# A change to a kernel

A Trainium2 kernel in raw Bass. Each change is traced through the code before it is run; then its result is given, and at the end why.

## The inputs

From the reference program:

~~~python
D_MODEL = 1024
BATCH = 1
SEQ = 128
DEPTH = 2
DEC_BATCH = 1
DEC_SEQ = 256
PAST_LEN = 128
GRID_W = 64
N_RG = (DEPTH + 1) // 2
N_GLA = DEPTH // 2
N_ADA = 6
EPS = 1e-6
D_RNN = D_MODEL
CONV_W = 4
CONV_LEFT = 2
RG_BLOCKS = 16
RG_BW = D_RNN // RG_BLOCKS
RG_C = 8.0
GLA_HEADS = 4
GLA_DK = D_MODEL // 2 // GLA_HEADS
GLA_DV = D_MODEL // GLA_HEADS
GLA_QK = GLA_HEADS * GLA_DK
GLA_V = GLA_HEADS * GLA_DV
GLA_RANK = 16
GLA_TAU = 16.0
GLA_CHUNK = 64
GLA_IN = 2 * GLA_QK + 2 * GLA_V + 2 * GLA_RANK
PEER_HEADS = 8
PEER_NKEYS = 128
PEER_N = PEER_NKEYS * PEER_NKEYS
PEER_DKEY = 256
PEER_HALF = PEER_DKEY // 2
PEER_TOPK = 16
PEER_BLOCK = 128
kernel_name = 'hybrid_rglru_gla_peer_diffusion_step'
~~~

The reference program's inputs, by name, type and shape:

~~~text
x_prompt: float32 [1, 128, 1024]
x_sample: float32 [1, 256, 1024]
state_rglru: float32 [1, 1, 2, 1024]
state_gla: float32 [1, 1, 2, 4, 128, 256]
c: float32 [1, 1024]
c_ctx: float32 [1024]
norm1_g: float32 [2, 1024]
norm2_g: float32 [2, 1024]
ada_w: float32 [2, 1024, 6144]
ada_b: float32 [2, 6144]
peer_wq: float32 [2, 1024, 2048]
peer_k1: float32 [2, 8, 128, 128]
peer_k2: float32 [2, 8, 128, 128]
peer_u: float32 [2, 16384, 1024]
peer_v: float32 [2, 16384, 1024]
rg_w_in: float32 [1, 1024, 2048]
rg_conv_w: float32 [1, 4, 1024]
rg_conv_b: float32 [1, 1024]
rg_wa: float32 [1, 2, 16, 64, 64]
rg_ba: float32 [1, 2, 1024]
rg_wi: float32 [1, 2, 16, 64, 64]
rg_bi: float32 [1, 2, 1024]
rg_lambda: float32 [1, 2, 1024]
rg_w_out: float32 [1, 1024, 1024]
gla_w_in: float32 [1, 1024, 3104]
gla_w_alpha: float32 [1, 2, 16, 512]
gla_b_alpha: float32 [1, 2, 512]
gla_norm_g: float32 [1, 1024]
gla_w_out: float32 [1, 1024, 1024]
final_norm_g: float32 [1024]
~~~

## The kernel

This version passes the check below. Parts that the changes do not touch are left out, as marked.

~~~python
from contextlib import ExitStack
import concourse.bass as bass
from concourse import mybir
P = 128
D = 1024
C = D // P
TP, TS = 128, 256
T = TP + TS
NT = T // P
DEPTH = 2
NMOD = 6
GRID_W = 64
# ... lines 13 to 15 left out
SW = 256
# ... lines 17 to 20 left out
HEADS, DK, DV = 4, 128, 256
CH = 64
# ... lines 23 to 25 left out
PH, NK, TOPK = 8, 128, 16
NEXP = NK * NK
NB = NT * PH
RS, DS = 10, 8
HALF = P // 2
PARTS = [range(4 * i, 4 * i + 4) for i in range(4)]
# ... lines 32 to 48 left out
for _j in range(4):
    SEQ += [("rg_in", _j)] + [("ada", next(_ada)) for _ in range(4)]
SEQ += [("ada", next(_ada)) for _ in range(8)]
for _j in range(4, 8):
    SEQ += [("rg_in", _j)] + [("ada", next(_ada)) for _ in range(4)]
SEQ += [("rg_out", _j) for _j in range(4)]
PLACE = {item: k for k, item in enumerate(SEQ)}
_more = PLACE["rg_out", 0]
SLOT = [k % (SLABS + 2) if k < _more else (k - _more) % SLABS for k in range(len(SEQ))]
TURN = [SLOT[:k].count(SLOT[k]) for k in range(len(SEQ))]
BEFORE = [max([i for i in range(k) if SLOT[i] == SLOT[k]], default=None) for k in range(len(SEQ))]
LAST_IN = {slot: max(k for k in range(_more) if SLOT[k] == slot) for slot in (SLABS, SLABS + 1)}
WIDTH, TILES, FIRST = (TP, TS), (1, 2), (0, 1)
CHUNKS = ((((0,), (1,)), 2), (((0, 1, 2), (3, 2, 1)), 4))
BASE = (4 * PH, 4 * NB)
# ... lines 64 to 96 stand in the diff
             "la_mm": 8, "la_ev": 8, "la_ln": 1, "z_mm": 1, "z_ev": 1, "bc_ready": 2, "dd_ready": 2, "gla_e": 5,
             "kst_ready": 2, "kin_ready": 2, "qin_ready": 2, "v_mm": 4, "v_ev": 4, "kt_mm": 2, "kt_ev": 2, "att_mm": 1,
             "att_ev": 1, "u_mm": 16, "gla_state": 16, "o_mm": 8, "o_ev": 16, "oss_mm": 4, "o_sd": 4, "o_rstd": 4,
             "g_mm": 8, "g_ev": 8, "og_ready": 4, "out_mm": 8, "out_ev": 8, "rt_mm": 2, "rt_ev": 2}
def use_kind(name):
    return name.rstrip("0123456789.")
def done_after(s, n):
# ... lines 104 to 109 stand in the diff
        self.due = next(steps, None)
    def run(self, slot):
        while self.due is not None and self.due <= slot:
# ... lines 113 to 115 left out
        self.eng, self.sem, self.n = eng, sem, 0
# ... lines 117 to 124 left out
def build(nc, x_t, pos_t, vecs, ident_d, mask_d, iota_d, keys_t, ada_w, peer_wq, peer_uv, rg_w_in,
          rg_wa, rg_wi, rg_w_out, gla_w_in, gla_w_z, w_alpha, state_gla, gla_w_out, y_t, st_rg, st_gla):
    ctx = ExitStack()
    with ctx:
# ... lines 129 to 131 left out
        def sem(name):
            if name not in sems:
                sems[name] = ctx.enter_context(nc.semaphore(name))
            return sems[name]
# ... lines 136 to 179 left out
        row = [arena[:, 2 * i * D:2 * (i + 1) * D] for i in range(RS)]
# ... lines 181 to 195 left out
        la = [area[:, C * TP:C * TP + 1024], xtok_of[1]]
# ... lines 197 to 199 left out
        qk = [p_room[:, 0:1024], slabs[:, 3 * C * SW:4 * C * SW]]
        vtok = [p_room[:, 1024:2048].rearrange("p (t v) -> p t v", t=1),
                spare[:, 2048:4096].rearrange("p (t v) -> p t v", t=2)]
        kst_tok = [xtok_of[0].rearrange("p (d t f) -> p d t f", d=2, t=1),
# ... lines 204 to 212 left out
        att2 = [[a.rearrange("p (h i) -> p h i", h=HEADS) for a in two] for two in att2]
# ... lines 214 to 230 left out
        dots = [sb(f"dots{i}", [P, TOPK]) for i in range(NT)]
        gelu = [sb(f"gelu{i}", [P, TOPK]) for i in range(NT)]
        wts = [sb(f"wts{i}", [P, TOPK]) for i in range(NT)]
        psum = ctx.enter_context(nc.psum_tensor("psum", [P, 8 * 512], F32))
        bank = [psum[:, i * 512:(i + 1) * 512] for i in range(8)]
# ... lines 236 to 242 stand in the diff
        vec_in, const_in, x_in, pos_in, bd_in, mask_in = (
            sem(n) for n in ("vec_in", "const_in", "x_in", "pos_in", "bd_in", "mask_in"))
        keys_in, w_in = sem("keys_in"), [sem(f"w_in{i}") for i in range(2)]
        SEG = [(0, TP), (TP, T)]
# ... lines 247 to 253 stand in the diff
            layer, rest = divmod(b, NB)
            t, h = divmod(rest, PH)
# ... lines 256 to 258 left out
        def _(sp):
# ... lines 260 to 274 left out
            def wait_item(m):
                kind, j = ITEMS[m]
                s = int(kind[-1])
                if kind[:2] == "wq":
                    sp.wait_ge(sem(f"q_mm{s}"), 2 * (j + 1))
                elif j < 4:
                    sp.wait_ge(sem("qk_mm"), 2 * j + 2 + s * BY_PROMPT["qk_mm"])
                elif j < 8:
                    sp.wait_ge(sem("v_mm"), TILES[s] * (j - 3) + s * BY_PROMPT["v_mm"])
                elif j < 12:
                    sp.wait_ge(sem("g_mm"), 2 * (j - 8) + 2 + s * BY_PROMPT["g_mm"])
                else:
                    sp.wait_ge(sem("out_mm"), 2 * (j - 12) + 2 + s * BY_PROMPT["out_mm"])
# ... lines 288 to 312 left out
            for i in range(2):
                sp.wait_ge(sem(f"st_gla_out{i}"), 16 * HEADS)
        @block.gpsimd
        def _(pool):
# ... lines 317 to 332 left out
        def _(act):
# ... lines 334 to 345 left out
            for kind, w in enumerate((rg_wa, rg_wi)):
                for d in range(2):
                    for half in range(2):
                        act.dma_start(bd[64 * half:64 * half + 64, 2 * d + kind, :, 64 * half:64 * half + 64],
                                      w[0, d].rearrange("(c two) i j -> two i c j", two=2)[half]).then_inc(bd_in, 16)
            link(act.activation(lamv[:, 0, :], vec[:, V_LAM:V_LAM + 2 * C], ACT.Abs))
            act.activation(lamv[:, 1, :], lamv[:, 0, :], ACT.Exp, scale=-1.0).then_inc(sem("lam_exp"), 1)
            def rows(group):
                act.wait_ge(sem("ada_used"), 8 * (group + 1))
                if group:
                    act.wait_ge(sem("ada_cols"), group)
                act.activation(ada_rows, bank[5 + group % 3], ACT.Copy).then_inc(sem("ada_rows"), 1)
# ... lines 358 to 408 left out
            def query(h, half, t0=0):
                act.wait_ge(sem("q_mm0"), 2 * h + half + 1)
                act.activation(qT[half][:, t0 * P:T], bank[6 + half][:, t0 * P:T], ACT.Copy).then_inc(sem("q_ev0"), 1)
            def scores(h, half, t0=0):
                act.wait_ge(sem("s_mm0"), 2 * h + half + 1)
                if t0 == 0:
                    act.activation(score[0][:, h, half, 0, :], bank[6 + half][:, 0:NK], ACT.Copy)
                act.activation(score[1][:, h, half, :, :],
                               bank[6 + half][:, NK:NT * NK].rearrange("p (t k) -> p t k", k=NK), ACT.Copy
# ... lines 418 to 422 left out
            def tile_sum(k):
                act.wait_ge(row_free, PH * (k + 1) * TOPK)
                act.wait_ge(sem("tile_mm"), k)
                if k in (0, NT):
                    act.wait_ge(sem("q_ev0" if k == 0 else "og_ready"), 2 * PH if k == 0 else 2 * HEADS)
                for i in range(2):
                    act.activation(total[:, i, :], acc[i], ACT.Copy).then_inc(sem("acc_ev"), 1)
            def gla(s):
                n, at, g0 = WIDTH[s], BASE[s], USE_AT[s]
                def gs(name):
                    return sem(name)
                def past(name):
                    return s * BY_PROMPT[name]
# ... lines 436 to 442 stand in the diff
                def norm_rest(i):
                    act.wait_ge(gs("gss_ready"), i - 1 + past("gss_ready"))
                    act.activation(sd[:, 0:n], use_bank(s, f"ss{i}")[:, 0:n], ACT.Sqrt, scale=1.0 / D,
                                   bias=vec[:, V_EPS:V_EPS + 1]).then_inc(gs("gsd_ready"), 1)
                def modulate_part(i):
                    part = i - 2
                    for c in range(C):
                        if c % 2 == 0:
                            act.wait_ge(gs("gxn_ready"), 4 * part + c // 2 + 1 + past("gxn_ready"))
                        act.activation(hseg[s][:, c, :], hseg[s][:, c, :], ACT.Identity,
                                       scale=gs_of[1][:, part, c, s:s + 1],
                                       bias=mods_of[1][:, 3 * part * C + c, s:s + 1]).then_inc(gs("gh_ready"), 1)
                def qk_copy(i):
                    act.wait_ge(gs("qk_mm"), i + 1 + past("qk_mm"))
# ... lines 457 to 463 stand in the diff
                    h, t = divmod(i, TILES[s])
                    act.wait_ge(gs("v_mm"), i + 1 + past("v_mm"))
                    act.activation(vtok[s][:, t, h * DV:(h + 1) * DV], use_bank(s, f"v{i}")[:, 0:DV], ACT.Copy
# ... lines 467 to 474 stand in the diff
                        act.dma_start(state[1][h % 2][:, d, 3 * d, :], state_gla[d, h]).then_inc(sem(f"s0_in{h % 2}"), 16)
                def final(h):
                    act.wait_ge(gs("gla_state"), 4 * (h + 1) + past("gla_state"))
                    for d in range(2):
# ... lines 479 to 492 stand in the diff
                        act.activation(oT[s][:, 2 * h + i, :], use_bank(s, f"o{h}.{i}")[:, 0:n], ACT.Copy
                                       ).then_inc(gs("o_ev"), 1)
                def head_deviation(h):
# ... lines 496 to 498 left out
                    act.activation(sd[:, 0:n], use_bank(s, f"oss{h}")[:, 0:n], ACT.Sqrt, scale=1.0 / DV,
# ... lines 500 to 502 left out
                if s:
                    act.wait_ge(sem("s_mm1"), 2 * PH)
                    act.wait_ge(sem("oss_mm"), HEADS)
# ... lines 506 to 510 left out
                yield at + 3
                modulate_part(2)
# ... lines 513 to 536 stand in the diff
                act.activation(la[s], bc[s], ACT.Exp, scale=1.0 / TAU).then_inc(gs("gla_e"), 1)
                act.activation(kin[s], bc[s], ACT.Exp, scale=-1.0 / TAU).then_inc(gs("gla_e"), 1)
# ... lines 539 to 541 left out
                for d in range(2):
                    last = CH - 1 if d == 0 else 0
# ... lines 544 to 602 stand in the diff
                                   ).then_inc(gs("rt_ev"), 1)
# ... lines 604 to 615 stand in the diff
                                       bank[6 + half][:, 0:n].rearrange("p (t k) -> p t k", k=NK), ACT.Copy
                                       ).then_inc(sem("s_ev" + q), 1)
# ... lines 618 to 621 left out
            def peer():
# ... lines 623 to 625 left out
                for g in range(6):
                    act.wait_ge(sem("xt_mm"), g + 1)
                    act.activation(xtok[:, g * 512:(g + 1) * 512], bank[4 + g % 2], ACT.Copy).then_inc(sem("xt_ev"), 1)
# ... lines 629 to 637 left out
                for b in range(NBLK):
                    r = b % NT
                    for i, part in enumerate(PARTS):
                        p = slice(part[0], part[-1] + 1)
                        step = len(PARTS) * b + i
                        act.wait_ge(sem("dots_ready"), step + 1)
                        act.activation(gelu[r][:, p], dots[r][:, p], ACT.Gelu_apprx_tanh
                                       ).then_inc(sem("gelu_ready"), 1)
                        act.wait_ge(sem("w_ready"), step + 1)
                        for j in part:
# ... lines 648 to 650 left out
                            act.activation(diag[j % DS][:, :], ident2[:, :], ACT.Copy,
                                           scale=wts[r][:, j:j + 1]).then_inc(sem("diag_ready"), 1)
                        if i in (1, 2) and b + 2 < PH:
                            query(b + 2, i - 1)
                        elif i == 3 and b + 2 < PH:
# ... lines 656 to 666 stand in the diff
            modulate(0)
            act.wait_ge(sem("xpad_zero"), 1)
            for n in range(C):
                act.wait_ge(sem("rg_in_mm"), n + 1)
                act.activation(xpad[:, n, PAD_L:PAD_L + TP], bank[n % 4][:, 0:TP], ACT.Copy)
                act.activation(xpad[:, n, S0 + PAD_L:S0 + PAD_L + TS], bank[n % 4][:, TP:T], ACT.Copy
                               ).then_inc(sem("rg_in_ev"), 1)
            rows(1)
            for d in range(2):
                if d == 1:
                    rows(2)
                for kind, dst, col in ((0, g_a[d], V_BA), (1, g_i[d], V_BI)):
                    for c in range(C):
                        n = (2 * d + kind) * C + c
                        act.wait_ge(sem("rg_gate_mm"), n + 1)
                        act.activation(dst[:, c, :], bank[n % 4][:, 0:WX], ACT.Sigmoid,
# ... lines 683 to 711 left out
        def _(pe):
# ... lines 713 to 715 left out
            def ada_slabs(n):
                nonlocal ada_at
                for four in range(ada_at, ada_at + n, 4):
                    group = four // 8
                    out = bank[5 + group % 3]
                    if four % 8 == 0:
                        if group >= 3:
                            pe.wait_ge(sem("ada_rows"), group - 2)
# ... lines 724 to 736 left out
            def ada_columns(group):
                pe.wait_ge(sem("ada_rows"), group + 1)
# ... lines 739 to 741 left out
                else:
                    pe.wait_ge(sem("ada_mod"), group)
# ... lines 744 to 764 left out
            def routing():
                for g in range(6):
                    if g >= 2:
                        pe.wait_ge(sem("xt_ev"), g - 1)
                    for i in range(4):
                        mm = pe.transpose(bank[4 + g % 2][:, i * P:(i + 1) * P],
                                          hP[:, (g % 2) * 4 + i, (g // 2) * P:(g // 2 + 1) * P], ident[:, :])
                    mm.then_inc(sem("xt_mm"), 1)
            def wait_item(kind, j):
                m = ITEM_AT[kind, j]
                pe.wait_ge(w_in[m % 2], 16 * (m // 2 + 1))
                return w_slab[m % 2]
            def gla(s):
                n, at, nt = WIDTH[s], BASE[s], TILES[s]
                steps, ends = CHUNKS[s]
                taken = 0
                def gs(name):
                    return sem(name)
                def past(name):
                    return s * BY_PROMPT[name]
# ... lines 785 to 792 stand in the diff
                def sum_squares(i):
# ... lines 794 to 804 left out
                def q_and_k(i):
                    columns(f"qk{i}", i, i // 2, hseg[s], gs("qk_mm"))
                def decay(i):
                    if i == 0:
                        pe.wait_ge(gs("z_ev"), 1 + past("z_ev"))
                    pe.matmul(take(f"la{i}")[:, 0:n], wal[s][:, i * P:(i + 1) * P], zT[s], start=True, stop=True
                              ).then_inc(gs("la_mm"), 1)
                def values(i):
                    h, t = divmod(i, nt)
                    out, slab_ = take(f"v{i}"), wait_item(f"gla{s}", 4 + h)
                    for c in range(C):
                        mm = pe.matmul(out[:, 0:SW], hseg[s][:, c, t * P:(t + 1) * P], slab_[:, c, :],
                                       start=(c == 0), stop=(c == C - 1))
                    mm.then_inc(gs("v_mm"), 1)
                def turn_keys(i):
                    d, t = divmod(i, nt)
                    out = take(f"kt{i}")
                    pe.wait_ge(gs("kst_ready"), d + 1 + past("kst_ready"))
                    for h in range(HEADS):
                        o = (d * HEADS + h) * n + t * P
                        mm = pe.transpose(out[:, h * P:(h + 1) * P], labs[s][:, o:o + P], ident[:, :])
                    mm.then_inc(gs("kt_mm"), 1)
                def attention(t):
                    out = take(f"att{t}")
                    pe.wait_ge(gs("qin_ready"), 2 + past("qin_ready"))
                    pe.wait_ge(gs("kin_ready"), 2 + past("kin_ready"))
                    for odd in range(2):
                        for d in range(2):
                            for h in range(HEADS):
                                o = (d * HEADS + h) * n + t * P + odd * CH
                                mm = pe.matmul(out[odd * CH:(odd + 1) * CH, (4 * d + h) * CH:(4 * d + h + 1) * CH],
                                               kin[s][:, o:o + CH], la[s][:, o:o + CH], start=True, stop=True)
                    mm.then_inc(gs("att_mm"), 1)
                def updates(h):
# ... lines 839 to 845 stand in the diff
                            r = (k % 2) * CH
                            pe.matmul(take(f"u{h}.{i}")[:, 0:DV], kst_tok[s][r:r + CH, d, k // 2, h * P:(h + 1) * P],
                                      vtok[s][r:r + CH, k // 2, h * DV:(h + 1) * DV], start=True, stop=True
                                      ).then_inc(gs("u_mm"), 1)
                            i += 1
                def gate(h):
                    for i in range(2):
                        columns(f"g{h}.{i}", i, 8 + h, hseg[s], gs("g_mm"))
                def outputs(h):
                    pe.wait_ge(gs("gla_state"), n_updates(s) * (h + 1) + past("gla_state"))
                    pe.wait_ge(gs("att_ev"), nt + past("att_ev"))
# ... lines 857 to 859 left out
                    for v2 in range(2):
                        out = take(f"o{h}.{v2}")
                        vs = slice(v2 * P, (v2 + 1) * P)
                        for t in range(nt):
                            terms = [(t * P, P, vtok[s][:, t, h * DV + v2 * P:h * DV + (v2 + 1) * P], att2[s][t][:, h, :])]
                            for k in (2 * t, 2 * t + 1):
                                for d in range(2):
                                    o = (d * HEADS + h) * n + k * CH
                                    if s:
                                        terms.append((k * CH, CH, st[:, d, k, vs], la[s][:, o:o + CH]))
                                    elif k != d:
                                        terms.append((k * CH, CH, st[:, d, 0, vs], la[s][:, o:o + CH]))
                            for i, (o, width, l, r) in enumerate(terms):
                                mm = pe.matmul(out[:, o:o + width], l, r, start=(i == 0),
                                               stop=(i == len(terms) - 1), skip_group_check=True)
                        mm.then_inc(gs("o_mm"), 1)
                def head_norm(h):
                    out = take(f"oss{h}")
                    pe.wait_ge(gs("o_ev"), 4 * h + 3 + past("o_ev"))
                    for i in range(2):
                        mm = pe.matmul(out[:, 0:n], ones[:, :], osq[s][i], start=(i == 0), stop=(i == 1))
                    mm.then_inc(gs("oss_mm"), 1)
                def turn_tokens(i):
                    t, half = divmod(i, 2)
                    out = take(f"rt{i}")
# ... lines 885 to 887 left out
                yield at + 1
# ... lines 889 to 970 stand in the diff
                    for half in range(2):
                        for c in range(C):
                            mm = pe.matmul(bank[6 + half][:, 0:n], slab_[:, c, half * P:(half + 1) * P], hseg[s][:, c, :],
# ... lines 974 to 976 left out
                    for half in range(2):
                        pe.wait_ge(sem("q_ev" + q), 2 * h + half + 1)
                        o = (2 * h + half) * NK
                        for t in range(TILES[s]):
                            mm = pe.matmul(bank[6 + half][:, t * P:(t + 1) * P], qT[half][:, t * P:(t + 1) * P],
# ... lines 982 to 987 left out
            def peer():
# ... lines 989 to 1020 left out
                def clear():
                    for i in range(4):
                        pe.matmul(bank[i], zrow[0:1, :], zrow[0:1, 0:1].to_broadcast([1, 512]), start=True, stop=True,
# ... lines 1024 to 1037 left out
                def turn(k):
                    pe.wait_ge(sem("acc_ev"), 2 * (k + 1))
                    if k < DEPTH * NT - 1:
                        clear()
                    if k > 0:
# ... lines 1043 to 1049 stand in the diff
                        for i in range(2):
                            o = (c % 4) * P + HALF * i
                            mm = pe.matmul(bank[4 + c // 4][:, o:o + HALF], total[:, i, c * P:(c + 1) * P], ident2[:, :],
# ... lines 1053 to 1096 left out
            for n in range(C):
                if n >= 4:
                    pe.wait_ge(sem("rg_in_ev"), n - 3)
                project("rg_in", n, bank[n % 4][:, 0:T], hT, sem("rg_in_mm"),
# ... lines 1101 to 1118 left out
            for n in range(C, 2 * C):
# ... lines 1120 to 1123 left out
                project("rg_in", n, bank[n % 4][:, 0:T], hT, sem("rg_in_mm"))
# ... lines 1125 to 1129 left out
            for n in range(C):
# ... lines 1131 to 1134 left out
                project("rg_out", n, bank[n % 4][:, 0:T], gate_br, sem("rg_out_mm"),
# ... lines 1136 to 1144 left out
        def _(dve):
# ... lines 1146 to 1166 left out
            def modulation(group):
                dve.wait_ge(sem("ada_cols"), group + 1)
# ... lines 1169 to 1178 left out
                if group % 3 != 1:
                    part = group % 3 // 2
                    dve.wait_ge(sem("ada_mod"), group + 1)
# ... lines 1182 to 1198 left out
            def top16(two):
# ... lines 1200 to 1204 left out
                second = []
# ... lines 1206 to 1208 left out
                for m, (vals, room, v, i) in zip(second, two):
                    link.need(m)
                    last = link.mark(dve.max_index(i[:, 8:16], v[:, 8:16], room))
                return last
            def row_tops(b):
                layer, t, h = placed(b)
                s = min(t, 1)
                if layer == 0 and b >= 2:
                    dve.wait_ge(sem("s_ev0"), 2 * (min(b, PH - 1) + 1))
# ... lines 1218 to 1257 left out
            def gla(s):
                n, at, nt = WIDTH[s], BASE[s], TILES[s]
                half = HEADS * n
                parts = [slice(0, half), slice(half, 2 * half)]
                n_u = 0
                def gs(name):
                    return sem(name)
                def past(name):
                    return s * BY_PROMPT[name]
# ... lines 1267 to 1281 left out
                def mask_tile(t):
                    dve.wait_ge(gs("att_mm"), t + 1 + past("att_mm"))
                    link(dve.memset(attm[s], 0.0))
                    link(dve.copy_predicated(attm[s], mask[:, :], use_bank(s, f"att{t}")))
                    for r in (0, CH):
                        link(dve.tensor_tensor(att2[s][t][r:r + CH, :, r:r + CH],
                                               attm[s][r:r + CH, 0:256].rearrange("p (h i) -> p h i", h=HEADS),
                                               attm[s][r:r + CH, 256:512].rearrange("p (h i) -> p h i", h=HEADS), ALU.add))
                    dve.memset(flag[:, :], 0.0).then_inc(gs("att_ev"), 1)
                def states(h):
                    nonlocal n_u
                    st = state[s][h % 2]
                    if h >= 2:
                        dve.wait_ge(gs("o_mm"), 2 * (h - 1) + past("o_mm"))
# ... lines 1296 to 1298 left out
                        dve.wait_ge(sem(f"s0_in{h % 2}"), 32 * (h // 2 + 1))
                    order = (((0, 1), (1, 0)), ((0, 1, 2), (3, 2, 1)))[s]
# ... lines 1301 to 1307 stand in the diff
                                to = k + 1 if d == 0 else k - 1
                                ins = dve.scalar_tensor_tensor(st[:, d, to, :], st[:, d, k, :], g, u, ALU.mult, ALU.add)
# ... lines 1310 to 1314 left out
                            n_u += 1
                            dve.wait_ge(gs("gla_state"), n_u + past("gla_state"))
                def gated(h):
# ... lines 1318 to 1322 left out
                    for v2 in range(2):
                        c = 2 * h + v2
                        link(dve.scalar_tensor_tensor(oT[s][:, c, :], oT[s][:, c, :], vec[:, V_GNG + c:V_GNG + c + 1],
# ... lines 1326 to 1340 stand in the diff
                                       ).then_inc(gs("bc_ready"), 1)
                dve.tensor_tensor_scan(bc[s][:, 2 * half - 1:half - 1:-1], keep[:, 2 * half - 1:half - 1:-1],
                                       la[s][:, 2 * half - 1:half - 1:-1], 0.0, ALU.mult, ALU.add
                                       ).then_inc(gs("bc_ready"), 1)
                dve.wait_ge(gs("bc_ready"), 2 + past("bc_ready"))
                for d in range(2):
                    b3 = bc[s][:, parts[d]].rearrange("p (n i) -> p n i", i=CH)
                    last = CH - 1 if d == 0 else 0
                    dve.tensor_tensor(labs[s][:, parts[d]].rearrange("p (n i) -> p n i", i=CH),
                                      b3[:, :, last:last + 1].to_broadcast([P, half // CH, CH]), b3, ALU.subtract
# ... lines 1351 to 1354 left out
                qv, kv = qk[s][:, 0:half], qk[s][:, half:2 * half]
                for d in range(2):
# ... lines 1357 to 1398 stand in the diff
                add_tile(0)
                yield from gla(0)
# ... lines 1401 to 1407 left out
            def peer():
                def dot(n):
                    b, j = divmod(n, TOPK)
                    layer, t, h = placed(b)
                    r = b % NT
                    if j == 0 and layer == 1 and h == 0 and t < 2:
                        dve.wait_ge(sem("rt_ev"), 2 * TILES[t] + t * BY_PROMPT["rt_ev"])
# ... lines 1415 to 1420 left out
                def weigh(step):
                    b, i = divmod(step, len(PARTS))
                    q, r = b % 4, b % NT
                    p = slice(4 * i, 4 * i + 4)
                    dve.wait_ge(sem("gelu_ready"), step + 1)
# ... lines 1426 to 1592 left out
~~~

## The check

Each version is built for the chip and then run in the instruction-level simulator with its race detector on. The run must end, and the outputs must be finite and agree with the reference within bounds. A version can fail by a data race, a semaphore race, a deadlock, NaN or inf, wrong values, a read of memory that it has not written, or a refusal by the build. The simulator fills memory that was never written with NaN and refuses most reads of bytes that still belong to an earlier tile.

## Change 1, to the kernel above

~~~diff
--- before.py
+++ after.py
@@ -64,33 +64,36 @@
 ITEMS = ([("wq0", h) for h in range(PH)] + [("gla0", j) for j in range(16)] + [("wq1", h) for h in range(PH)]
          + [("gla1", j) for j in range(16)] + [("wq2", h) for h in range(PH)])
 ITEM_AT = {item: m for m, item in enumerate(ITEMS)}
-def v_slot(s, i):
-    return 9 + (i + 1) // 2 if s else 9 + i
+V_SLOTS = ((8, 9, 10, 11), (8, 9, 9, 10, 10, 11, 12, 13))
+QK_SLOTS = (3, 4, 5, 6, 6, 7, 7, 8)
 def n_updates(s):
     return 6 if s else 4
 def psum_uses(s):
-    at = {1: ["ss2"], 4: ["z", "qk0"], 5: ["la0", "la1", "la2", "la3", "qk1"], 6: ["la4", "la5", "la6", "la7", "qk2"],
-          7: ["qk3", "qk4"], 8: ["qk5", "qk6"], 9: ["qk7"], 10: [], 11: [], 12: [], 13: []}
-    for i in range(HEADS * TILES[s]):
-        at[v_slot(s, i)].append(f"v{i}")
-    at[12] += [f"kt{i}" for i in range(2 * TILES[s])]
-    at[13] += [f"att{i}" for i in range(TILES[s])]
+    at = {slot: [] for slot in range(1, 30)}
+    at[1], at[3] = ["ss2"], ["z"]
+    at[4], at[5] = ["la0", "la1", "la2", "la3"], ["la4", "la5", "la6", "la7"]
+    for i, slot in enumerate(QK_SLOTS):
+        at[slot].append(f"qk{i}")
+    for i, slot in enumerate(V_SLOTS[s]):
+        at[slot].append(f"v{i}")
+    at[11] += [f"kt{i}" for i in range(3 if s else 2)]
+    at[12] = ["kt3"] * s + at[12]
+    at[12] += [f"att{i}" for i in range(TILES[s])]
     u = [[f"u{h}.{i}" for i in range(n_updates(s))] for h in range(HEADS)]
     two = {k: [[f"{k}{h}.{i}" for i in range(2)] for h in range(HEADS)] for k in "go"}
-    at[14] = u[0]
-    at[15] = u[1] + two["g"][0]
-    at[16] = two["o"][0] + two["g"][1]
-    at[17] = ["oss0"] + two["o"][1] + u[2]
-    at[18] = ["oss1"] + two["g"][2] + two["o"][2] + u[3]
-    at[19] = ["oss2"] + two["g"][3] + two["o"][3]
+    at[13] += u[0]
+    at[14] = u[1] + two["g"][0]
+    at[15] = two["o"][0] + two["g"][1]
+    at[16] = u[2] + ["oss0"]
+    at[17] = two["o"][1] + u[3]
+    at[18] = ["oss1"] + two["g"][2] + two["o"][2]
+    at[19] = two["g"][3] + two["o"][3] + ["oss2"]
     at[20] = ["oss3"]
     for n in range(C):
-        at.setdefault(21 + n // 2, []).append(f"out{n}")
-    at[26] = ["ss3"]
-    at[28] = [f"rt{i}" for i in range(2 * TILES[s])]
+        at[22 + n // 2].append(f"out{n}")
+    at[27] = ["ss3"]
+    at[29] = [f"rt{i}" for i in range(2 * TILES[s])]
     return [name for slot in sorted(at) for name in at[slot]]
-USES = [psum_uses(s) for s in range(2)]
-USE_AT = [{name: n for n, name in enumerate(uses)} for uses in USES]
 DONE_BY = {"ss": "gsd_ready", "z": "z_ev", "la": "la_ev", "qk": "qk_ev", "v": "v_ev", "kt": "kt_ev", "att": "att_ev",
            "u": "gla_state", "o": "o_ev", "g": "g_ev", "oss": "o_sd", "out": "out_ev", "rt": "rt_ev"}
 BY_PROMPT = {"gsq_ready": 16, "gss_ready": 2, "gsd_ready": 2, "gxn_ready": 8, "gh_ready": 16, "qk_mm": 8, "qk_ev": 8,
@@ -104,6 +107,22 @@
     kind = use_kind(USES[s][n])
     count = sum(use_kind(name) == kind for name in USES[s][:n + 1])
     return DONE_BY[kind], (2 * count if kind == "o" else count) + s * BY_PROMPT[DONE_BY[kind]]
+IN_TWOS = ("la", "u", "g", "o", "out")
+USES = [psum_uses(s) for s in range(2)]
+USE_AT = [{name: n for n, name in enumerate(uses)} for uses in USES]
+def rooms(s):
+    place, groups = [], []
+    for n, name in enumerate(USES[s]):
+        kind = use_kind(name)
+        second = kind in IN_TWOS and sum(use_kind(other) == kind for other in USES[s][:n]) % 2
+        if second:
+            groups[-1].append(n)
+        else:
+            groups.append([n])
+        place.append((4 + (len(groups) - 1) % 4, len(groups) - 1, SW * int(second)))
+    prior = [[groups[g - 4][-1]] if g >= 4 else [] for _, g, _ in place]
+    return place, prior, [group[-1] for group in groups[-4:]]
+ROOMS = [rooms(s) for s in range(2)]
 class Slots:
     def __init__(self, steps):
         self.steps = steps
@@ -236,7 +255,8 @@
         acc = [psum[:, i * D:(i + 1) * D] for i in range(2)]
         SUMS = {0: bank[4], 1: bank[4], 2: bank[0]}
         def use_bank(s, name):
-            return bank[4 + USE_AT[s][name] % 4]
+            b, _, o = ROOMS[s][0][USE_AT[s][name]]
+            return bank[b][:, o:512]
         slab_in = [sem(f"slab_in{i}") for i in range(SLABS + 2)]
         row_in = [sem(f"row_in{i}") for i in range(RS)]
         u_used, row_free = sem("u_used"), sem("row_free")
@@ -247,7 +267,7 @@
         SELECT = {(b, 1): b + 1 for b in list(range(1, PH)) + list(range(NB + PH + 2, NB + 2 * PH))}
         SELECT.update({(b, 1): b + 2 for b in list(range(PH, NB + PH - 2)) + list(range(NB + 2 * PH, NBLK - 2))})
         SELECT.update({(PH - 1, 2): PH + 1, (NB + 2 * PH - 1, 2): NB + 2 * PH + 1,
-                       (NB + PH - 1, 2): NB + PH, (NB + PH, 2): NB + PH + 1, (NB + PH + 1, 1): NB + PH + 2})
+                       (NB + PH - 1, 3): NB + PH, (NB + PH, 2): NB + PH + 1, (NB + PH + 1, 1): NB + PH + 2})
         def chosen(b):
             return [SELECT[b, i] for i in range(4) if (b, i) in SELECT]
         def placed(b):
@@ -436,7 +456,7 @@
                 def norm_squares(i):
                     for c in range(C):
                         if i == 3:
-                            yield at + 22 + c // 2
+                            yield at + 23 + c // 2
                             act.wait_ge(gs("out_ev"), c + 1 + past("out_ev"))
                         act.activation(hseg[s][:, c, :], xT[:, c, SEG[s][0]:SEG[s][1]], ACT.Square
                                        ).then_inc(gs("gsq_ready"), 1)
@@ -457,7 +477,7 @@
                     act.activation(qk[s][:, i * n:(i + 1) * n], use_bank(s, f"qk{i}")[:, 0:n], ACT.Copy,
                                    scale=DK ** -0.5 if i < 4 else 1.0).then_inc(gs("qk_ev"), 1)
                 def la_copy(i):
-                    act.wait_ge(gs("la_mm"), i + 1 + past("la_mm"))
+                    act.wait_ge(gs("la_mm"), (i | 1) + 1 + past("la_mm"))
                     act.activation(la[s][:, i * n:(i + 1) * n], use_bank(s, f"la{i}")[:, 0:n], ACT.Identity,
                                    bias=vec[:, V_BAL + i:V_BAL + i + 1]).then_inc(gs("la_ev"), 1)
                 def v_copy(i):
@@ -467,8 +487,9 @@
                                    ).then_inc(gs("v_ev"), 1)
                 def initial(h):
                     if h < 2:
-                        act.wait_ge(gs("att_mm"), TILES[s] + past("att_mm"))
                         act.wait_ge(gs("kt_mm"), 2 * TILES[s] + past("kt_mm"))
+                        if h == 0:
+                            act.wait_ge(gs("att_mm"), TILES[s] + past("att_mm"))
                     else:
                         act.wait_ge(gs("o_mm"), 2 * (h - 1) + past("o_mm"))
                     for d in range(2):
@@ -479,14 +500,14 @@
                         act.dma_start(st_gla[d, h], state[0][h % 2][:, d, 1, :]).then_inc(sem(f"st_gla_out{h % 2}"), 16)
                 def gate(h):
                     for i in range(2):
-                        act.wait_ge(gs("g_mm"), 2 * h + i + 1 + past("g_mm"))
+                        act.wait_ge(gs("g_mm"), 2 * h + 2 + past("g_mm"))
                         if h >= 2:
                             act.wait_ge(gs("og_ready"), h - 1 + past("og_ready"))
                         act.activation(silu_g[s][h % 2][:, i, :], use_bank(s, f"g{h}.{i}")[:, 0:n], ACT.Silu
                                        ).then_inc(gs("g_ev"), 1)
                 def output(h):
                     for i in range(2):
-                        act.wait_ge(gs("o_mm"), 2 * h + i + 1 + past("o_mm"))
+                        act.wait_ge(gs("o_mm"), 2 * h + 2 + past("o_mm"))
                         if h:
                             act.wait_ge(gs("oss_mm"), h + past("oss_mm"))
                         act.activation(osq[s][i], use_bank(s, f"o{h}.{i}")[:, 0:n], ACT.Square).then_inc(gs("o_ev"), 1)
@@ -513,24 +534,23 @@
                 yield at + 4
                 act.wait_ge(gs("z_mm"), 1 + past("z_mm"))
                 act.activation(zT[s], use_bank(s, "z")[0:2 * RANK, 0:n], ACT.Copy).then_inc(gs("z_ev"), 1)
+                qk_copy(0)
                 yield at + 5
-                qk_copy(0)
                 for i in range(4):
                     la_copy(i)
+                qk_copy(1)
                 yield at + 6
-                qk_copy(1)
                 for i in range(4, 8):
                     la_copy(i)
-                yield at + 7
                 act.wait_ge(gs("la_ev"), 8 + past("la_ev"))
                 link(act.activation(labs[s], la[s], ACT.Abs))
                 link(act.activation(labs[s], labs[s], ACT.Exp, scale=-1.0))
                 act.activation(labs[s], labs[s], ACT.Ln, bias=1.0).then_inc(gs("la_ln"), 1)
                 qk_copy(2)
-                yield at + 8
+                yield at + 7
                 qk_copy(3)
                 qk_copy(4)
-                yield at + 9
+                yield at + 8
                 qk_copy(5)
                 qk_copy(6)
                 act.wait_ge(gs("bc_ready"), 2 + past("bc_ready"))
@@ -544,59 +564,58 @@
                     act.activation(gdec[:, d * HEADS * nc_:(d + 1) * HEADS * nc_],
                                    bc[s][:, d * HEADS * n:(d + 1) * HEADS * n].rearrange("p (n i) -> p n i", i=CH)[:, :, last],
                                    ACT.Exp, scale=1.0 / TAU).then_inc(gs("gla_e"), 1)
-                yield at + 10
+                yield at + 9
                 qk_copy(7)
                 done = 0
-                for slot in range(10, 14):
+                for slot in range(9, 15):
                     yield at + slot
-                    while done < HEADS * TILES[s] and (v_slot(s, done) < slot or slot == 12 and v_slot(s, done) == 12):
+                    while done < HEADS * TILES[s] and V_SLOTS[s][done] < slot:
                         v_copy(done)
                         done += 1
-                for i in range(2 * TILES[s]):
-                    act.wait_ge(gs("kt_mm"), i + 1 + past("kt_mm"))
-                    act.activation(kst_tok[s][:, i // TILES[s], i % TILES[s], :], use_bank(s, f"kt{i}"), ACT.Copy
-                                   ).then_inc(gs("kt_ev"), 1)
-                while done < HEADS * TILES[s]:
-                    v_copy(done)
-                    done += 1
-                yield at + 14
-                if s:
-                    initial(0)
-                    initial(1)
+                    if slot in (12, 13):
+                        for i in ((0, 1, 2), (3,))[slot - 12] if s else ((0, 1), ())[slot - 12]:
+                            act.wait_ge(gs("kt_mm"), i + 1 + past("kt_mm"))
+                            act.activation(kst_tok[s][:, i // TILES[s], i % TILES[s], :], use_bank(s, f"kt{i}"), ACT.Copy
+                                           ).then_inc(gs("kt_ev"), 1)
+                    if slot == 13 and s:
+                        initial(1)
+                        initial(0)
                 yield at + 15
+                if not s:
+                    final(0)
                 gate(0)
                 yield at + 16
-                if not s:
-                    final(0)
+                if s:
+                    initial(2)
+                else:
                     final(1)
                 output(0)
                 gate(1)
                 yield at + 17
-                if s:
-                    initial(2)
                 head_deviation(0)
-                output(1)
                 yield at + 18
                 if s:
                     initial(3)
+                else:
+                    final(2)
+                output(1)
+                yield at + 19
+                if not s:
+                    final(3)
                 head_deviation(1)
                 gate(2)
                 output(2)
-                yield at + 19
+                yield at + 20
                 head_deviation(2)
                 gate(3)
                 output(3)
-                if not s:
-                    final(2)
-                    final(3)
-                yield at + 20
+                yield at + 21
                 head_deviation(3)
                 yield from norm_squares(3)
-                yield at + 26
+                yield at + 28
                 norm_rest(3)
-                yield at + 27
                 modulate_part(3)
-                yield at + 28
+                yield at + 30
                 for i in range(2 * TILES[s]):
                     act.wait_ge(gs("rt_mm"), i + 1 + past("rt_mm"))
                     act.activation(xtok_of[s][:, i * 512:(i + 1) * 512], use_bank(s, f"rt{i}"), ACT.Copy
@@ -604,12 +623,12 @@
             def late_queries(s):
                 n, q = WIDTH[s], str(s + 1)
                 for h in range(PH):
-                    start = BASE[s] + (32 if s == 0 else 28) + 3 * h
+                    start = BASE[s] + (32 if s == 0 else 29) + 3 * h
                     yield start + 1
                     for half in range(2):
                         act.wait_ge(sem("q_mm" + q), 2 * h + half + 1)
                         act.activation(qT[half][:, 0:n], bank[6 + half][:, 0:n], ACT.Copy).then_inc(sem("q_ev" + q), 1)
-                    yield start + (2 if h or not s else 1)
+                    yield start + 2
                     for half in range(2):
                         act.wait_ge(sem("s_mm" + q), 2 * h + half + 1)
                         act.activation(score[s][:, h, half, :, :],
@@ -656,11 +675,12 @@
                             scores(b + 2, 0)
                         elif i == 0 and 0 < b and b + 1 < PH:
                             scores(b + 1, 1)
-                        if step % 32 == 31:
-                            tile_sum(step // 32)
+                        if step % 32 == 0 and step:
+                            tile_sum(step // 32 - 1)
                         slots.run(step)
                     for n in chosen(b):
                         exps(n)
+                tile_sum(DEPTH * NT - 1)
             squares(0)
             deviation(0)
             rows(0)
@@ -785,8 +805,8 @@
                 def take(name):
                     nonlocal taken
                     assert USES[s][taken] == name, (name, USES[s][taken])
-                    if taken >= 4:
-                        said, count = done_after(s, taken - 4)
+                    for user in ROOMS[s][1][taken]:
+                        said, count = done_after(s, user)
                         pe.wait_ge(sem(said), count)
                     taken += 1
                     return use_bank(s, name)
@@ -839,7 +859,7 @@
                     i = 0
                     if h == 0:
                         pe.wait_ge(gs("kt_ev"), 2 * nt + past("kt_ev"))
-                        pe.wait_ge(gs("v_ev"), HEADS * nt + past("v_ev"))
+                    pe.wait_ge(gs("v_ev"), nt * (h + 1) + past("v_ev"))
                     order = (((0, 1), (1, 0)), ((0, 1, 2), (3, 2, 1)))[s]
                     for d in range(2):
                         for k in order[d]:
@@ -889,82 +909,77 @@
                 pe.wait_ge(sem("added"), (1, 3)[s])
                 pe.wait_ge(sem("s_ev0" if s == 0 else "s_ev1"), 2 * PH)
                 sum_squares(2)
-                yield at + 4
+                yield at + 3
                 pe.wait_ge(sem("wz_in"), 32 * (s + 1))
                 pe.wait_ge(gs("gh_ready"), C + past("gh_ready"))
                 out = take("z")
                 for c in range(C):
                     mm = pe.matmul(out[0:2 * RANK, 0:n], wz[:, c, :], hseg[s][:, c, :], start=(c == 0), stop=(c == C - 1))
                 mm.then_inc(gs("z_mm"), 1)
-                q_and_k(0)
-                yield at + 5
-                for i in range(4):
-                    decay(i)
-                q_and_k(1)
-                yield at + 6
-                for i in range(4, 8):
-                    decay(i)
-                q_and_k(2)
-                for slot in (7, 8):
+                q_done = v_done = 0
+                for slot in range(3, 14):
                     yield at + slot
-                    q_and_k(2 * slot - 11)
-                    q_and_k(2 * slot - 10)
-                yield at + 9
-                q_and_k(7)
-                done = 0
-                for slot in (9, 10, 11, 12, 13):
-                    yield at + slot
-                    while done < HEADS * nt and v_slot(s, done) == slot:
-                        values(done)
-                        done += 1
+                    if slot in (4, 5):
+                        for i in range(4 * slot - 16, 4 * slot - 12):
+                            decay(i)
+                    if slot == 12 and s:
+                        turn_keys(3)
+                    while q_done < 8 and QK_SLOTS[q_done] == slot:
+                        q_and_k(q_done)
+                        q_done += 1
+                    while v_done < HEADS * nt and V_SLOTS[s][v_done] == slot:
+                        values(v_done)
+                        v_done += 1
+                    if slot == 11:
+                        for i in range(3 if s else 2):
+                            turn_keys(i)
                     if slot == 12:
-                        for i in range(2 * nt):
-                            turn_keys(i)
-                for t in range(nt):
-                    attention(t)
+                        for t in range(nt):
+                            attention(t)
+                updates(0)
                 yield at + 14
-                updates(0)
-                yield at + 15
                 updates(1)
                 gate(0)
-                yield at + 16
+                yield at + 15
                 outputs(0)
                 gate(1)
+                yield at + 16
+                updates(2)
+                head_norm(0)
                 yield at + 17
-                head_norm(0)
                 outputs(1)
-                updates(2)
+                updates(3)
                 yield at + 18
                 head_norm(1)
                 gate(2)
                 outputs(2)
-                updates(3)
                 yield at + 19
-                head_norm(2)
                 gate(3)
                 outputs(3)
+                head_norm(2)
                 yield at + 20
                 head_norm(3)
                 for i in range(C):
-                    yield at + 21 + i // 2
+                    yield at + 22 + i // 2
                     pe.wait_ge(gs("og_ready"), HEADS + past("og_ready"))
                     columns(f"out{i}", i, 12 + i // 2, oT[s], gs("out_mm"))
-                yield at + 26
+                yield at + 27
                 sum_squares(3)
-                yield at + 28
+                yield at + 29
                 pe.wait_ge(gs("gh_ready"), 2 * C + past("gh_ready"))
                 for i in range(2 * nt):
                     turn_tokens(i)
             def late_queries(s):
                 n, q = WIDTH[s], str(s + 1)
                 for h in range(PH):
-                    start = BASE[s] + (32 if s == 0 else 28) + 3 * h
+                    start = BASE[s] + (32 if s == 0 else 29) + 3 * h
                     yield start
                     if h == 0:
-                        for last in range(len(USES[s]) - 4, len(USES[s])):
+                        for last in ROOMS[s][2]:
                             said, count = done_after(s, last)
                             pe.wait_ge(sem(said), count)
                         pe.wait_ge(keys_in, 16 * (s + 2))
+                        pe.wait_ge(sem("gh_ready"), 2 * C + s * BY_PROMPT["gh_ready"])
                     else:
                         pe.wait_ge(sem("s_ev" + q), 2 * h)
                     slab_ = wait_item("wq" + q, h)
@@ -1043,7 +1058,7 @@
                         pe.wait_ge(sem("added"), k)
                     if k in (1, 3):
                         s = k // 2
-                        for last in range(len(USES[s]) - 4, len(USES[s])):
+                        for last in ROOMS[s][2]:
                             said, count = done_after(s, last)
                             pe.wait_ge(sem(said), count)
                     for c in range(C):
@@ -1301,7 +1316,7 @@
                     nch = n // CH
                     for d in range(2):
                         for i, k in enumerate(order[d]):
-                            dve.wait_ge(gs("u_mm"), n_u + 1 + past("u_mm"))
+                            dve.wait_ge(gs("u_mm"), (n_u | 1) + 1 + past("u_mm"))
                             u = use_bank(s, f"u{h}.{n_u % n_updates(s)}")[:, 0:DV]
                             g = gdec[:, (d * HEADS + h) * nch + k:(d * HEADS + h) * nch + k + 1]
                             if s:
@@ -1326,15 +1341,15 @@
                                                       rstd[:, 0:n], ALU.mult, ALU.mult))
                         ins = dve.tensor_tensor(oT[s][:, c, :], oT[s][:, c, :], silu_g[s][h % 2][:, v2, :], ALU.mult)
                     ins.then_inc(gs("og_ready"), 1)
-                yield at + 3
+                yield at + 2
                 seg_norm(2)
-                yield at + 7
+                yield at + 5
                 keep = kin[s]
                 link(dve.memset(keep, 1.0))
                 for d, col in ((0, 0), (1, CH - 1)):
                     ins = dve.memset(keep[:, parts[d]].rearrange("p (n i) -> p n i", i=CH)[:, :, col:col + 1], 0.0)
                 link(ins)
-                yield at + 8
+                yield at + 7
                 dve.wait_ge(gs("la_ln"), 1 + past("la_ln"))
                 link(dve.scalar_tensor_tensor(la[s], la[s], 0.0, labs[s], ALU.min, ALU.subtract))
                 dve.tensor_tensor_scan(bc[s][:, 0:half], keep[:, 0:half], la[s][:, 0:half], 0.0, ALU.mult, ALU.add
@@ -1357,42 +1372,43 @@
                     dve.tensor_tensor(labs[s][:, parts[d]], labs[s][:, parts[d]], kv, ALU.mult).then_inc(gs("kst_ready"), 1)
                 for d in range(2):
                     dve.tensor_tensor(kin[s][:, parts[d]], kin[s][:, parts[d]], kv, ALU.mult).then_inc(gs("kin_ready"), 1)
-                yield at + 11
                 for d in range(2):
                     dve.tensor_tensor(la[s][:, parts[d]], la[s][:, parts[d]], qv, ALU.mult).then_inc(gs("qin_ready"), 1)
-                yield at + 13
+                yield at + 12
                 dve.wait_ge(mask_in, 16)
                 dve.wait_ge(gs("z_ev"), 1 + past("z_ev"))
                 dve.wait_ge(gs("la_mm"), 8 + past("la_mm"))
                 for t in range(nt):
                     link(dve.memset(att2[s][t], 0.0))
-                yield at + 14
+                yield at + 13
                 for t in range(nt):
                     mask_tile(t)
+                yield at + 14
                 dve.wait_ge(gs("gla_e"), 5 + past("gla_e"))
                 states(0)
                 yield at + 15
                 states(1)
                 yield at + 17
                 states(2)
+                yield at + 18
                 gated(0)
-                yield at + 18
                 states(3)
+                yield at + 20
                 gated(1)
-                yield at + 19
+                yield at + 21
                 gated(2)
-                yield at + 20
+                yield at + 22
                 gated(3)
                 for c in range(C):
-                    yield at + 22 + c // 2
-                    dve.wait_ge(gs("out_mm"), c + 1 + past("out_mm"))
+                    yield at + 23 + c // 2
+                    dve.wait_ge(gs("out_mm"), (c | 1) + 1 + past("out_mm"))
                     out, gate = use_bank(s, f"out{c}")[:, 0:n], mods_of[1][:, 2 * C + c, s:s + 1]
                     x = xT[:, c, SEG[s][0]:SEG[s][1]]
                     if s:
                         x = x.rearrange("p (r w) -> p r w", r=ROWS)
                         out = out.rearrange("p (w r) -> p r w", r=ROWS)
                     dve.scalar_tensor_tensor(x, out, gate, x, ALU.mult, ALU.add).then_inc(gs("out_ev"), 1)
-                yield at + 27
+                yield at + 28
                 seg_norm(3)
             def beside():
                 yield BASE[0] + 1
~~~

### Trace

1. Hunks in order.
 - Tables: `V_SLOTS`, `QK_SLOTS` and a new `psum_uses` reorder the users of banks 4 to 7.
 - `rooms(s)`: pairs `la`, `u`, `g`, `o`, `out` into one bank, the second at column 256.
 - `use_bank`: returns `bank[b][:, o:512]`.
 - `SELECT`: block 32 moves from (31, 2) to (31, 3).
 - ACT: slots move; pair waits on `la_mm`, `g_mm`, `o_mm`; `initial(1)` loses `att_mm`; `tile_sum` moves one step later.
 - PE: `take` waits by group, `v_ev` is waited per head, slots move, and a `gh_ready` wait is added.
 - DVE: pair waits on `u_mm` and `out_mm`, slots move, `qin` joins the `kin` slot.

2. Does the PE take names in table order, as the assert demands? For s=1, slot 3 gives ss2 earlier, then z, qk0. Slot 4 gives la0-3, qk1; slot 5 gives la4-7, qk2; slots 6 to 8 give qk3 to qk7, v0. Slot 9: v1, v2. Slot 10: v3, v4. Slot 11: v5, kt0-2. Slot 12: kt3, v6, att0, att1. Slot 13: v7, u0. The PE loop emits decay, `turn_keys(3)`, q, v, then `turn_keys` at 11 and `attention` at 12. For s=0, slot 11 gives v3, kt0, kt1 and slot 12 gives att0. The tail (u1 g0; o0 g1; u2 oss0; o1 u3; oss1 g2 o2; g3 o3 oss2; oss3; out; ss3; rt) matches too.

3. Are partners always adjacent, so that `groups[-1]` is the right group? la counts 8, u counts 4 or 6 per head, g and o two per head, out eight. Each run is even and unbroken. Widths: n=256 at offset 256 ends at 512; `u` uses DV=256. Each pair fits 2 KiB.

4. Does the second matmul's `start=True` harm the first result? The Trainium skill's PSUM page says `first_mm` clears bits over the bank, not data. The first use is complete when the second starts. In `outputs`, each `t` finishes its group before the next start, and v2=0 finishes before v2=1. No accumulation is reopened.

5. Can a reader touch the bank while the partner is written? That would be a collision on bank and quadrant. `(i | 1) + 1` gives la_mm 2, 2, ..., 8, 8. `(n_u | 1) + 1` gives 2, 2, ..., 24, 24 for s=1 and never splits a head. g and o wait for 2h+2; out waits for 2, 2, ..., 8, 8. All five paired kinds are covered.

6. Reuse of a bank: `prior` names the last use of group g-4. Consumers go in order, so the last count covers both. For o, `2 * count` gives 4 at head 0, matching four `o_ev` increments. The second partner repeats the wait harmlessly. The four final groups for s=1 are rt0 to rt3; for s=0 they are out6/7, ss3, rt0, rt1.

7. First groups: ss2 is in bank 4, z in 5, qk0 in 6, la0/1 in 7. The waits on `added` and `s_ev` before `sum_squares(2)` close the earlier use of these banks.

8. Is there a cycle among slots? s=1 by hand. PE 12 kt3 waits v5, copied at ACT 12. v6 waits kt0, and the ACT copies kt0-2 at 12. PE 13 v7 waits kt3, ACT 13. u0.2 waits att0, DVE 13. PE 14 u1.0 waits v7, ACT 14. PE 15 o0 waits u1.0/1, DVE 15. PE 16 u2.4 waits o0, ACT 16, which needs only PE 15. PE 17 u3.4 waits oss0, ACT 17. PE 18 oss1 waits o1, ACT 18, and `initial(3)` there needs o_mm 4 from PE 17. PE 19 o3 waits oss1, ACT 19. No wait returns to a later instruction.

9. ACT 20 `gate(3)` waits og_ready 2 from `gated(1)` at DVE 20. That needs `head_deviation(1)`, ACT 19. ACT 19 `gate(2)` waits `gated(0)`, DVE 18. These close.

10. Items of `w_slab`: the PE takes items 0-3, 4-7, 8-11, 12-15 in order, since all values precede `gate(0)`. `updates(h)` waits `nt * (h + 1)` of `v_ev`, exactly the heads it reads, and `outputs(h)` follows it.

11. States: `initial(2)` waits o_mm 2, the last readers of head 0's buffer. `initial(1)` no longer waits `att_mm`; what `state[1][1]` overlaps is left out, so the removed wait is not decided. `initial(0)` still holds both waits. For s=0, `final(0)` at ACT 15 precedes `states(2)` at DVE 17.

12. `tile_sum(0)` now follows step 32's diagonals. The PE, done with step 31, waits acc_ev 2. DS=8 holds two steps of diagonals, so ACT can make step 32's once step 30's are freed. The last call after the loop supplies k=5. Six sums remain.

13. Tightest place: PE slot 96+29=125 in `late_queries(1)` waits for rt_ev, copied at ACT slot 126. ACT must pass step 126 while the PE has finished at least 124. Diagonals of 126 reuse those of 124, and row 507 reuses row 497 of ten, also in step 124. It closes, unless DVE looks further ahead in left-out lines.

14. Scores of block 32 come at ACT 127; `SELECT` now asks at step 127, and `dot(512)` must come after. Blocks 33 and 34 meet at steps 130 and 133, with ACT at 130 and 133. Whether selection stands after `weigh` of that step is left out. The zero distance is a risk, not a shown cycle.

15. DVE's `qin` multiply moves directly behind `kin`, on disjoint buffers. `att_mm` still follows both by `qin_ready` and `kin_ready`. The early `keep` memset touches `kin`, whose overlap is unseen.

16. Weighing: no printed line gives a race, bad index or certain cycle. The riskiest new access is the read of half a bank beside its partner's write, closed by `(n_u | 1) + 1` and its kin. What remains is a possible deadlock near steps 125 to 127 or a hidden overlap. The forecast is a pass with moderate confidence.

Verdict before the run: it passes the check (chance of passing: 64 in 100).

### Result

The version failed with a data race.

~~~text
PsumBankConflict: PSUM bank conflict (core 0): PE WRITE(psum) and the earlier PE WRITE(psum) both use PSUM bank 5, partitions 0-31, and nothing orders them: the earlier instruction is PE instruction #1791 and engine PE is only synchronized with PE instructions through #1742. PSUM collision: two Tensor Engine matmuls from different row tiles (stationary operands at SBUF partitions 0 and 64, tiling mode 64x128) write the same PSUM bank quadrant (partitions 0-127 and 0-127) without ordering. The PE array runs different row tiles of one tiling mode concurrently; on trn2 this is NRT error 1004 (PSUM_COLLISION) at 4 or more fp32 columns per matmul and silently wrong sums at 1-2 columns.
Prior Instruction I-8910 :  PE Matmult wait:S[v_ev]>=4 out=[dt.float32@psum_set+2560:[[4096, 128], [1, 256]]] in=[dt.float32@slabs_set+1024:[[8192, 64], [1, 256]], dt.float32@xtok_set:[[3096, 64], [1, 128]]] start_tensor_calc=True stop_tensor_calc=True tile_size=(64, 128) tile_position=(0, 0)  update:S[u_mm]++1
Current Instruction I-8912 :  PE Matmult wait:S[v_ev]>=4 out=[dt.float32@psum_set+2816:[[4096, 128], [1, 256]]] in=[dt.float32@slabs_set+525312:[[8192, 64], [1, 256]], dt.float32@xtok_set+198144:[[3096, 64], [1, 128]]] start_tensor_calc=True stop_tensor_calc=True tile_size=(64, 128) tile_position=(64, 0)  update:S[u_mm]++1
~~~

## Trying a fix

The message names two PE writes from different row tiles into bank 5. Offsets 2560 and 2816 are columns 0 and 256: `rooms(0)` makes `u0.0` and `u0.1` group 21, bank 4 + 21 % 4 = 5. `order[0]` gives k = 0 then 1, so `r` is 0 then 64, which are the tile positions. Both partners only wait `v_ev` 4, for v3 of group 17; nothing waits for the first matmul before the second. Entry "u" of `IN_TWOS` set this off; step 4 took queue order for completion. Every `u` pair of both prompts alternates `r`. The repair must complete the first partner before the second starts, so the PE waits on `u_mm` there and pairing stays. Other printed pairs keep one row start, `la` likely so, since `wal` is left out.

~~~diff
--- before.py
+++ after.py
@@ -865,4 +865,6 @@
                         for k in order[d]:
                             r = (k % 2) * CH
+                            if i % 2:
+                                pe.wait_ge(gs("u_mm"), n_updates(s) * h + i + past("u_mm"))
                             pe.matmul(take(f"u{h}.{i}")[:, 0:DV], kst_tok[s][r:r + CH, d, k // 2, h * P:(h + 1) * P],
                                       vtok[s][r:r + CH, k // 2, h * DV:(h + 1) * DV], start=True, stop=True
~~~

For odd `i` the count `n_updates(s) * h + i + past("u_mm")` is exactly the number of earlier `u` matmuls, the pair's first included. It starts at 1 for prompt 0 and at 17 for prompt 1. The wait needs only earlier PE work, so it adds no cycle. The remaining risk was hidden until now: the unseen overlap behind `initial(1)` without `att_mm`, and the tight slots near steps 125 to 127. A pass remains more likely than not. Chance of passing: 72 in 100.

The patched version deadlocked.

~~~text
DeadlockException: Deadlock detected!
simulate(): machine quiescent with 48 timeline(s) still parked — deadlock:
  core 0 I-12014: parked on DeviceAcquire { device: Engine { engine: PE, component: WAIT_STAGE }, role: OTHER, parts: DeviceParts { mask: 65535, mode: 0 } }
  core 0 I-12014: parked on SemWait { wait: SyncWait { sync_type: semaphore, id: 181, ant_name: Some("diag_ready"), wait_mode: sem_ge_imm, wait_value: Some(522), wait_reg: None }, receive_overhead_ns: 29 }
  core 0 I-12015: parked on DeviceAcquire { device: Engine { engine: PE, component: WAIT_STAGE }, role: OTHER, parts: DeviceParts { mask: 65535, mode: 0 } }
  core 0 I-12016: parked on DeviceAcquire { device: Engine { engine: PE, component: WAIT_STAGE }, role: OTHER, parts: DeviceParts { mask: 65535, mode: 0 } }
[cut]
~~~

### A second try, on top of the first

The first fault is gone: no bank conflict is reported, and a deadlock that it hid shows. The printed message is cut. The PE lacks `diag_ready` 522; steps make four diagonals, so 520 end step 129 and ACT has not finished step 130's. Its step needs `dots_ready` and `w_ready` 131 before `slots.run(130)`. The start `29` puts late query h = 1 at 96 + 29 + 3 = 128 and its score copy at 130; it was 129. `SELECT` still asks for block 33 at (32, 2), step 130. Likely DVE waits there for those scores before `weigh(130)`, a cycle that step 14 raised as a risk. Selection must follow the copy by a step. Block 34 has the same slip, 133 against (33, 1). Moving both entries keeps the new slots; block 32 at (31, 3) got past.

~~~diff
--- before.py
+++ after.py
@@ -268,5 +268,5 @@
         SELECT.update({(b, 1): b + 2 for b in list(range(PH, NB + PH - 2)) + list(range(NB + 2 * PH, NBLK - 2))})
         SELECT.update({(PH - 1, 2): PH + 1, (NB + 2 * PH - 1, 2): NB + 2 * PH + 1,
-                       (NB + PH - 1, 3): NB + PH, (NB + PH, 2): NB + PH + 1, (NB + PH + 1, 1): NB + PH + 2})
+                       (NB + PH - 1, 3): NB + PH, (NB + PH, 3): NB + PH + 1, (NB + PH + 1, 2): NB + PH + 2})
         def chosen(b):
             return [SELECT[b, i] for i in range(4) if (b, i) in SELECT]
~~~

Block 33 is now selected at step 131 after scores at 130, and block 34 at 134 after 133. Block 35 already has 137 after 136. No key of `SELECT` collides, and `chosen` still yields each of blocks 2 to 47 once, before its first step. Entry (32, 3) has the same place before its block as (31, 3), which ran. The risk is the unseen DVE order and gather lookahead, and a fault after step 130 that no run has reached. Chance of passing: 68 in 100.

The patched version passed the check.

The run confirms both mends together, though not on a chip. The `u_mm` wait orders the partners of each `u` pair; the `SELECT` edit moves blocks 33 and 34 one step later and keeps the new slots. "Selection must follow the copy by a step" is too strong: block 32 is copied and selected at step 127 and passed. That DVE waits before `weigh(130)` was a guess at left-out lines. Block 34's entry was not tested alone.

## Why change 1 failed

The deciding rule is on the Trainium skill's PSUM page: software must order matmuls of different row tiles of one tiling mode that write one bank and quadrant, disjoint columns or not. Issue order does not do it. On a chip the page reports error 1004 at four or more columns, and these write 256. Before the change, `bank[4 + USE_AT[s][name] % 4]` gave neighbours different banks, and reuse of a bank that held a `u` result waited for `gla_state`.

The second rule is about order inside a step: DVE may not wait for a score copy that ACT reaches only after work of DVE's that comes later. ACT runs its slots after the step's diagonals, and these need `w_ready`. The old start `28` left a step between copy and selection for block 33; the new one left none. Which DVE wait closes the cycle rests on left-out lines.

The trace in hindsight. Step 4 went wrong: "The first use is complete when the second starts." That took queue order for completion and considered only `has_written` bits. Step 5 then checked only a reader against a writer, and step 3 only that partners are adjacent and that the pair fits in 2 KiB. Step 16 carried the error into the forecast: it named the reader beside its partner's write as the riskiest access, when it was the partner's write beside the first write.

The slice `kst_tok[s][r:r + CH, ...]` and the line that sets `r` were printed, so the operands' partitions could have been compared. Step 16's claim that no printed line gives a race is therefore false. Step 6's "harmless" repeated wait is true, but it names only the group four back, never the partner.

Step 14 had the numbers of the second fault: blocks 33 and 34 meet at steps 130 and 133. It called the zero distance a risk, which was fair with the DVE order left out. Step 16 then placed the possible deadlock near steps 125 to 127, where none came; it came at step 130. The patched version keeps the zero distance for block 32 and passes, so distance alone does not decide.

To carry over. When a change packs two TensorE outputs into one PSUM bank, compare the start partitions of their operands. If they lie in different row tiles of one tiling mode and write the same quadrants, the second must come after the first matmul's completion through some chain of waits or an explicit drain, even with disjoint columns, or go to another bank. When it also moves a producer's slot, recount the distance to every consumer, since a first fault can hide a deadlock there.
